# A change to a kernel

A Trainium2 kernel in raw Bass. Each change is traced through the code before it is run; then its result is given, and at the end why.

## The inputs

From the reference program:

~~~python
D_MODEL = 1024
BATCH = 1
SEQ = 256
DEPTH = 2
GRID_W = 64
CTX_LEN = 256
ROPE_BASE = 10000.0
LN_EPS = 1e-5
DEEPNORM_ALPHA = (2 * DEPTH) ** 0.25
DEEPNORM_BETA = (8 * DEPTH) ** -0.25
N_EVEN = (DEPTH + 1) // 2
N_ODD = DEPTH // 2
H_A = 4
DK_A = D_MODEL // 8
DV_A = D_MODEL // 8
CHUNK_A = 128
RET_EXP_FWD = 5.0
RET_EXP_BWD = 5.5
H_B = 4
DK_B = D_MODEL // 16
DV_B = D_MODEL // 8
GLA_RANK = 16
GLA_TAU = 16.0
CHUNK_B = 64
AB_SPLITS = (H_A * DK_A, H_A * DK_A, H_A * DV_A, H_A * DV_A,
             H_B * DK_B, H_B * DK_B, H_B * DV_B, H_B * DV_B, GLA_RANK, GLA_RANK)
AB_IN = sum(AB_SPLITS)
AB_OUT = H_A * DV_A + H_B * DV_B
H_C = 8
DH_C = D_MODEL // 16
DV_C = 2 * DH_C
Q_BLOCK = 128
C_SPLITS = (H_C * 2 * DH_C, H_C * 2 * DH_C, H_C * DV_C)
C_IN = sum(C_SPLITS)
C_OUT = H_C * DV_C
LAMBDA_STD = 0.1
N_GROUPS = 4
EXPERTS_PER_GROUP = 8
N_EXPERTS = N_GROUPS * EXPERTS_PER_GROUP
TOP_K_EXPERT = 2
D_EXPERT = D_MODEL // 2
MOE_BLOCK = 128
N_ODD_2 = DEPTH // 2
def setup_inputs(seed=0):
    out = dict(first_inputs(seed))
    for name, value in second_inputs(seed + 1).items():
        if name != "x":
            out[name + "_2"] = value
    return out
def setup_inputs(seed=0):
    import zlib
    import numpy as np
    out = dict(_drawn_inputs(seed))
    spreads = {}
    factors = {'ada_b': 7.418,
     'ln1_b': 3.44,
     'ln2_b': 3.356,
     'ab_w_lr_f': 7.678,
     'ab_b_lr_f': 24.279,
     'ab_w_lr_b': 6.684,
     'ab_b_lr_b': 8.0,
     'ab_gn_a': 8.0,
     'ab_gn_b': 8.0,
     'c_lq1': 7.359,
     'c_lk1': 6.981,
     'c_lq2': 8.0,
     'c_lk2': 6.637,
     'c_subln_g': 8.0,
     'moe_b_grp': 8.0,
     'moe_b_rexp': 8.0,
     'ctx_2': 4.907,
     'a_q_ln_g_2': 8.0,
     'a_kv_ln_g_2': 8.0,
     'a_w_uq_2': 2.962,
     'a_w_uk_2': 3.304,
     'a_q_norm_g_2': 8.0,
     'a_k_norm_g_2': 8.0,
     'b_conf_dw_b_2': 8.0,
     'b_conf_ln_g_2': 42.873,
     'b_conf_ln_b_2': 119.047,
     'norm2_g_2': 5.653}
    for name, (base, spread) in spreads.items():
        noise = np.random.default_rng([zlib.crc32(name.encode()), seed]).standard_normal(out[name].shape)
        drawn = base * np.exp(spread * noise) if base else spread * noise
        out[name] = jnp.asarray(drawn.astype(out[name].dtype))
    for name, factor in factors.items():
        out[name] = (out[name] * factor).astype(out[name].dtype)
    return out
~~~

## The kernel

This version passes the check below. Parts that the changes do not touch are left out, as marked.

~~~python
from contextlib import ExitStack
import math
import numpy as np
import concourse.bass as bass
# ... lines 5 to 10 stand in the diff
AX_X = mybir.AxisListType.X
P = 128
D = 1024
KT = D // P
SEQ = 256
T = 2 * SEQ
# ... lines 17 to 23 stand in the diff
NG, EPG = 4, 8
# ... lines 25 to 30 stand in the diff
    tok = np.arange(SEQ)
    inv = 10000.0 ** (-np.arange(quarter, dtype=np.float64) / quarter)
    row, col = (tok // 64)[:, None] * inv, (tok % 64)[:, None] * inv
# ... lines 34 to 76 left out
class Count:
    def __init__(self, sem):
        self.sem, self.base, self.total = sem, 0, 0
    def up(self, times=1):
        self.total += times
        return self.sem
    def at(self, k):
        return self.base + k
def dims(ap, *free):
    return bass.AP(tensor=ap.tensor, offset=ap.offset, ap=[list(ap.ap[0])] + [list(f) for f in free])
def rows_to_all(ap_row, n):
    return bass.AP(tensor=ap_row.tensor, offset=ap_row.offset, ap=[[0, P], [1, n]])
def build_program(nc, I, out, debug=None):
# ... lines 90 to 92 left out
class Program:
    def __init__(self, nc, ctx, I, out, debug):
        self.nc, self.I, self.out, self.debug = nc, I, out, debug
# ... lines 96 to 102 left out
        self.bank = [ctx.enter_context(nc.psum_tensor(f"bank{i}", [P, 512], F32)) for i in range(8)]
# ... lines 104 to 106 left out
        self.actT = sb("actT", KT * T)
# ... lines 108 to 110 left out
        self.stat = sb("stat", 512)
        self.pw = sb("pw", 64)
        self.arena = sb("arena", ARENA)
        self.ident = self.misc[:, 0:P]
        self.before = self.misc[:, P:2 * P]
        self.ones = self.misc[:, 2 * P:3 * P]
        self.iota = self.misc[:, 3 * P:4 * P]
# ... lines 118 to 122 left out
        self.act_done = count("act_done")
        self.dve_done = count("dve_done")
        self.pool_done = count("pool_done")
        self.params_in = count("params_in")
        self.dve_chain = count("dve_chain")
        self.act_chain = count("act_chain")
        self.pool_chain = count("pool_chain")
# ... lines 130 to 136 stand in the diff
        self.sent = 0
        self.used = 0
    def stage(self):
        for c in self.counts:
            c.base = c.total
        return self.nc.Block(no_gpsimd_drain=True)
    def linker(self, eng, chain):
        def link(ins):
            ins.then_inc(chain.up(), 1)
            eng.wait_ge(chain.sem, chain.total)
# ... lines 147 to 157 left out
        _, k, n = self.W[i]
        s = i % R
        return self.ring[:, s * SLOT:s * SLOT + k * n].rearrange("p (k n) -> p k n", k=k)
    def feed(self, sp, upto):
        while self.sent < min(upto, len(self.W)):
            i = self.sent
            if i >= R:
                sem, value = self.freed[i - R]
                sp.wait_ge(sem, value)
            sp.dma_start(self.slot(i), self.W[i][0]).then_inc(self.loaded[i % R], 16)
# ... lines 168 to 170 left out
    def frees(self, w, c):
        self.freed[w] = (c.sem, c.total)
# ... lines 173 to 175 left out
    def A(self, off, n):
        assert off + n <= ARENA, (off, n)
        return self.arena[:, off:off + n]
# ... lines 179 to 182 left out
        for ci, (ns, tiles, _) in enumerate(chunks):
# ... lines 184 to 217 left out
            def _(sp):
                self.feed(sp, self.used + R)
            if params:
                @block.gpsimd
                def _(pool):
                    self.load_params(pool, params)
# ... lines 224 to 242 left out
    def st_transpose(self, src, nt, put, prep=None, nb=KT, bw=P, scale=1.0):
        nc = self.nc
        G = -(-nb // 4)
# ... lines 246 to 262 left out
            def _(act):
                for n in range(0, len(groups), 2):
                    dst, bank = taken(act, n)
                    nc.scalar.activation(dst, bank, ACT.Copy, scale=scale)
# ... lines 267 to 314 left out
    def st_add_norm(self, y, nt, i_gate, g_row, b_row, buf, finish=None):
# ... lines 316 to 318 left out
            def _(pool):
                self.load_params(pool, [(buf[:, 0:D], rows_to_all(g_row, D)), (buf[:, D:2 * D], rows_to_all(b_row, D))])
                self.rstd(pool, nt, self.dve_done.at(1))
# ... lines 322 to 347 left out
            def _(dve):
                for half, v in enumerate(cvecs):
                    ins = nc.vector.tensor_copy(dims(self.scx[:, 64 * half:], [P, KT], [1, 64]),
                                                dims(self.cols[:, 8 * v:], [1, KT], [0, 64]))
                ins.then_inc(self.dve_done.up(), 1)
# ... lines 353 to 358 left out
        nc, I = self.nc, self.I
# ... lines 360 to 362 left out
            def _(sp):
                self.feed(sp, R)
# ... lines 365 to 376 left out
            def _(act):
                act.wait_ge(self.params_in.sem, self.params_in.at(64))
                nc.scalar.activation(self.stat[:, 0:32], self.cols[:, 0:32], ACT.Silu).then_inc(self.act_done.up(), 1)
                act.wait_ge(self.act_done.sem, self.act_done.at(1))
                nc.scalar.activation(self.cols[:, 0:32], self.stat[:, 0:32], ACT.Copy)
    def rope(self, link, view, n, step, width, quarter, cos, sin, tmp):
# ... lines 383 to 386 left out
        for k in range(2):
            part = lambda ap, s, off: dims(ap[:, off * quarter:], [s, n], [2 * quarter, m], [1, quarter])
# ... lines 389 to 392 left out
    def mixer_ab(self):
        nc, I = self.nc, self.I
        O, VA, G, QKB, VB, LRT, QBT, XX = 0, 4096, 6144, 10240, 12288, 14336, 14848, 16896
        A = self.A
# ... lines 397 to 400 left out
        def dest(c, t):
            off = [O + t * D, O + t * D + 512, VA + t * 512, G + t * D, QKB + t * 512, VB + t * 512,
# ... lines 403 to 409 left out
            def _(pool):
                self.load_params(pool, [(A(rope_at, 512).rearrange("p (t n) -> p t n", t=2),
                                         I["k_rope_a"].rearrange("(t p) n -> p t n", p=P))])
# ... lines 413 to 428 left out
            def _(sp):
                self.feed(sp, self.used + R)
# ... lines 431 to 447 left out
        with self.stage() as block:
            @block.gpsimd
            def _(pool):
                self.load_params(pool, [(A(TAB[2 * i], 2048), I["k_ret"][:, 2048 * i:2048 * (i + 1)]) for i in range(2)])
# ... lines 452 to 459 left out
            def att(h, n, j, t):
                off = 1536 * (h % 2) + 512 * n + SEQ * j + P * t
# ... lines 462 to 479 left out
                    mm.then_inc(self.sem["mix_done"].up(), 1)
            @block.vector
            def _(dve):
                dve.wait_ge(self.params_in.sem, self.params_in.at(32))
                for h in range(4):
                    dve.wait_ge(self.pe_done.sem, self.pe_done.at(h + 1))
                    if h >= 2:
                        dve.wait_ge(self.sem["mix_done"].sem, self.sem["mix_done"].at(h - 1))
                    for n in range(3):
                        off = 1536 * (h % 2) + 512 * n
# ... lines 490 to 493 left out
            def _(act):
                for h in range(4):
                    act.wait_ge(self.sem["mix_done"].sem, self.sem["mix_done"].at(h + 1))
                    nc.scalar.activation(dims(A(O + h * P, 1), [D, 4], [1, P]), self.bank[6 + h % 2][:, :],
                                         ACT.Copy).then_inc(self.act_done.up(), 1)
# ... lines 499 to 511 left out
            def _(pe):
                pe.wait_ge(self.params_in.sem, self.params_in.at(80))
                for t in range(4):
                    nc.tensor.matmul(self.bank[t][:, :], self.arena[0:32, LRT + t * P:LRT + (t + 1) * P],
                                     wlr(slice(0, 32), 0, 512), start=True, stop=True).then_inc(self.pe_done.up(), 1)
# ... lines 517 to 529 left out
            def _(act):
                act.wait_ge(self.dve_done.sem, self.dve_done.at(1))
                nc.scalar.activation(self.actT[:, 0:2048], self.actT[:, 0:2048], ACT.Exp, scale=-1.0).then_inc(self.act_done.up(), 1)
                act.wait_ge(self.act_done.sem, self.act_done.at(1))
                nc.scalar.activation(self.actT[:, 0:2048], self.actT[:, 0:2048], ACT.Ln, bias=1.0).then_inc(self.act_done.up(), 1)
# ... lines 535 to 541 left out
            def _(pool):
                self.load_params(pool, [(A(GN, 512), rows_to_all(I["ab_gn_a"][0], 512)), (A(GN + 512, 512), rows_to_all(I["ab_gn_b"][0], 512))])
                self.rstd(pool, 32, self.dve_done.at(1))
            @block.scalar
            def _(act):
                nc.scalar.activation(A(XX + 1024, 4096), A(G, 4096), ACT.Silu).then_inc(self.act_done.up(), 1)
# ... lines 548 to 572 left out
    def gla_pair(self, pair, at):
        nc, A = self.nc, self.A
        QT, KTb = at["QBT"] + pair * T, at["QBT"] + 2 * T + pair * T
        LA, GT, QD, KD, KTT, KTOK = at["LA"], at["GT"], at["QD"], at["KD"], at["KTT"], at["KTOK"]
        actT = self.actT
# ... lines 578 to 580 left out
        with self.stage() as block:
# ... lines 582 to 609 left out
            def _(dve):
                for n in range(6):
                    dve.wait_ge(self.act_done.sem, self.act_done.at(n + 1))
# ... lines 613 to 662 left out
        with self.stage() as block:
            @block.tensor
            def _(pe):
                for h in range(2):
                    for t in range(4):
                        bank, col = self.bank[2 * h + t // 2], t % 2 * P
# ... lines 669 to 687 left out
        I = self.I
# ... lines 689 to 692 left out
    def expert_sources(self, layer, e):
        I, H = self.I, DE // 2
        pick = lambda w: w[layer][bass.ds(e, 1), :, :]
        cols = lambda w, c: pick(w)[:, :, c * H:(c + 1) * H].rearrange("o (k p) n -> p (o k) n", p=P)
        rows = lambda w, c: pick(w)[:, c * H:(c + 1) * H, :].rearrange("o (k p) n -> p (o k) n", p=P)
        g, u, d = I["moe_w_gate"], I["moe_w_up"], I["moe_w_down"]
        return [(cols(g, 0), KT, H), (cols(g, 1), KT, H), (cols(u, 0), KT, H), (cols(u, 1), KT, H),
# ... lines 700 to 708 stand in the diff
        L, GL, GM, GI, GF, GE, ES, EM, EI, EF = [W0 + 160 * i for i in range(10)]
        TMP, C1, V = W0 + 1600, W0 + 1800, W0 + 1900
        self.OV = W0 + 2000
        X = AX_X
        with self.stage() as block:
            @block.gpsimd
            def _(pool):
                self.load_params(pool, [
# ... lines 717 to 728 stand in the diff
                for t in range(nt):
                    for k in range(KT):
                        mm = nc.tensor.matmul(self.bank[t][:, 0:36], tok(t, k), A(WR + 36 * k, 36), start=(k == 0), stop=(k == KT - 1))
# ... lines 732 to 739 left out
            def _(dve):
# ... lines 741 to 755 left out
                V_.tensor_tensor(dims(A(GE, 1), [4, nt], [1, NG]), dims(A(L, 1), [36, nt], [1, NG]),
                                 dims(A(GM, 1), [8, nt], [0, NG]), ALU.subtract).then_inc(self.dve_done.up(), 1)
# ... lines 758 to 771 left out
                V_.tensor_tensor(A(V, nt), dims(A(EM + 1, 1), [8, nt]), dims(A(EM, 1), [8, nt]), ALU.subtract).then_inc(self.dve_done.up(), 1)
# ... lines 773 to 778 left out
                for t in range(nt):
# ... lines 780 to 786 stand in the diff
                link(V_.reciprocal(A(C1, nt), A(C1, nt)))
# ... lines 788 to 800 left out
                for t in range(nt):
                    ins = V_.scalar_tensor_tensor(dims(A(RS + t, 1), [nt, NE]), self.bank[4][:, NE * t:NE * (t + 1)], 1.0,
                                                  A(M + NE * t, NE), ALU.add, ALU.mult)
# ... lines 804 to 813 stand in the diff
        PAIRS = NE // 2
        bank = self.bank
        def per_turn(name, n):
# ... lines 817 to 834 stand in the diff
            @block.tensor
            def _(pe):
                pe.wait_ge(self.dve_done.sem, self.dve_done.at(1))
                gather(0).then_inc(sm["gather_done"].up(), 1)
            @block.scalar
            def _(act):
                act.wait_ge(sm["gather_done"].sem, sm["gather_done"].at(1))
                nc.scalar.activation(xs(0), bank[2][:, :], ACT.Copy).then_inc(sm["xs_ready"].up(), 1)
        with self.stage() as block:
            gateup_done, b_gu = per_turn("gateup_done", 2)
# ... lines 845 to 850 stand in the diff
            ys_ready, b_ys = per_turn("ys_ready", 2)
            h_ready, b_h = per_turn("h_ready", 2)
            pick_ready, b_pk = per_turn("pick_ready", 2)
# ... lines 854 to 857 left out
            def slot_free(sp, j, e):
                if j == 3:
                    sp.wait_ge(gateup_done, e + b_gu + 1)
                elif j == 5:
                    sp.wait_ge(down_done, e + b_dn + 1)
                else:
                    sp.wait_ge(used4, e * 4 + (base_w + 1 + min(j, 3)))
# ... lines 865 to 881 left out
            def _(pe):
                def piece(j, i, p):
# ... lines 884 to 886 left out
                    _, k, n = self.expert_slots[j]
# ... lines 888 to 900 stand in the diff
                        for half in range(2):
                            for f in range(2):
                                mm = nc.tensor.matmul(bank[4 + half][64 * i:64 * i + 64, :], A(HT + 256 * i + S * (2 * j + f), S),
# ... lines 904 to 906 left out
                with pe.Fori(0, PAIRS) as p:
                    pe.wait_ge(xs_ready, p * 2 + b_xs)
# ... lines 909 to 911 left out
                    for n in range(2 * nt):
                        t, half = n // 2, n % 2
                        if n >= 2:
# ... lines 915 to 923 stand in the diff
                    pe.wait_ge(weigh_ready, p + (b_we + 1))
                    pe.wait_ge(added, p * (2 * nt) + (b_ad + 2 * nt))
# ... lines 926 to 943 stand in the diff
                    for half in range(2):
                        ins = nc.scalar.activation(self.arena[rows, YS + half * 512:YS + half * 512 + 512], bank[4 + half][rows, :], ACT.Copy)
# ... lines 946 to 963 stand in the diff
                    pick(2 * p + 1, 1).then_inc(pick_ready, 1)
# ... lines 965 to 974 left out
                    pick(2 * p + 2, 0).then_inc(pick_ready, 1)
                    h(1, p)
                    dve.wait_ge(turned, p + (b_tu + 1))
                    nc.vector.tensor_copy(A(Q, P * nt), bank[6][:, 0:P * nt]).then_inc(turn_out, 1)
        with self.stage() as block:
            @block.tensor
            def _(pe):
                for n in range(2 * nt):
                    nc.tensor.matmul(bank[n][:, :], A(Q + n // 2 * P, P), A(YS + n % 2 * 512, 512),
                                     start=True, stop=True).then_inc(self.pe_done.up(), 1)
            @block.vector
            def _(dve):
                for n in range(2 * nt):
                    dve.wait_ge(self.pe_done.sem, self.pe_done.at(n + 1))
                    y = A(Y + n * 512, 512)
                    nc.vector.tensor_tensor(y, y, bank[n][:, :], ALU.add)
        self.overflow(layer, nt)
        self.st_add_norm(y_t, nt, 5, I["ln2_g"][layer], I["ln2_b"][layer], A(YS, 2048))
    def overflow_tables(self, link, nt):
        nc, A, V_ = self.nc, self.A, self.nc.vector
        n_ob = self.n_overflow(nt)
        CNT, NB, CUM, EID, OFF, FIN = [self.OV + 32 * i for i in range(6)]
# ... lines 997 to 1013 left out
        self.OFF, self.FIN = OFF, FIN
    def n_overflow(self, nt):
# ... lines 1016 to 1025 stand in the diff
        def expert(eng, ob):
            return eng.value_load(A(FIN + 1, n_ob)[0:1, bass.ds(ob, 1)].bitcast(I32), min_val=0, max_val=NE - 1)
        with self.stage() as block:
            @block.sync
            def _(sp):
                there = blocks(sp)
                with sp.Fori(0, n_ob) as ob:
                    with sp.If(there > ob):
                        e = expert(sp, ob)
                        for j, (src, k, n) in enumerate(self.expert_sources(layer, e)):
# ... lines 1036 to 1060 stand in the diff
            @block.scalar
            def _(act):
# ... lines 1063 to 1075 stand in the diff
            @block.tensor
            def _(pe):
                there = blocks(pe)
# ... lines 1079 to 1104 stand in the diff
                            for half in range(2):
                                for f in range(2):
                                    mm = nc.tensor.matmul(bank[4 + half][0:64, :], A(HT + S * (2 * j + f), S), w[:, f, half * 512:(half + 1) * 512],
                                                          start=(j == 0 and f == 0), stop=(j == 1 and f == 1))
# ... lines 1109 to 1117 stand in the diff
            sm[k] for k in ("score_done", "max_done", "exp_done", "mix_done", "turned", "aT_ready", "o_done", "o_out"))
        prob = lambda i, c: A(P0 + (i % 2) * 1024 + c * 512, 512)
# ... lines 1120 to 1124 left out
        with self.stage() as block:
            @block.tensor
            def _(pe):
                def scores(i):
# ... lines 1129 to 1133 left out
                    mm.then_inc(score_done.up(), 1)
                def turn(i):
                    pe.wait_ge(mix_done.sem, mix_done.at(i + 1))
                    if i >= 2:
                        pe.wait_ge(aT_ready.sem, aT_ready.at(i - 1))
# ... lines 1139 to 1141 left out
                def values(i):
                    pe.wait_ge(aT_ready.sem, aT_ready.at(i + 1))
                    if i >= 2:
                        pe.wait_ge(o_out.sem, o_out.at(i - 1))
# ... lines 1146 to 1148 left out
                    mm.then_inc(o_done.up(), 1)
# ... lines 1150 to 1159 left out
            def _(dve):
                link = self.linker(dve, self.dve_chain)
                def maxima(i):
                    dve.wait_ge(score_done.sem, score_done.at(i + 1))
# ... lines 1164 to 1170 left out
                def mix(i):
                    dve.wait_ge(exp_done.sem, exp_done.at(i + 1))
                    if i >= 2:
                        dve.wait_ge(turned.sem, turned.at(i - 1))
                        dve.wait_ge(o_out.sem, o_out.at(i - 1))
                    rec = nc.vector.reciprocal(dims(small(i, REC), [1, ncomp]), dims(small(i, SUM), [1, ncomp]))
                    if ncomp == 1:
                        rec.then_inc(mix_done.up(), 1)
# ... lines 1179 to 1182 left out
                    nc.vector.scalar_tensor_tensor(mixed(i), prob(i, 0), small(i, REC), mixed(i), ALU.mult,
                                                   ALU.subtract).then_inc(mix_done.up(), 1)
# ... lines 1185 to 1190 left out
            def _(act):
                def exps(i):
                    act.wait_ge(max_done.sem, max_done.at(i + 1))
                    if i >= 2:
                        act.wait_ge(mix_done.sem, mix_done.at(i - 1))
# ... lines 1196 to 1200 left out
                def take_turned(i):
                    act.wait_ge(turned.sem, turned.at(i + 1))
                    if i >= 2:
                        act.wait_ge(o_done.sem, o_done.at(i - 1))
# ... lines 1205 to 1221 left out
            def _(pool):
                self.load_params(pool, [(buf[64 * (t % 2):64 * (t % 2) + 64, (t // 2) * D:(t // 2 + 1) * D],
                                         self.xres[0:64, t * D:(t + 1) * D]) for t in range(4)])
            @block.vector
            def _(dve):
                dve.wait_ge(self.params_in.sem, self.params_in.at(64))
                nc.vector.tensor_copy(self.xres[:, 0:2 * D], buf)
    def mixer_c(self):
        nc, I, A = self.nc, self.I, self.A
        QR, K, V, QT, KTT, O, XX = 0, 2048, 6144, 10240, 12288, 16384, 18432
# ... lines 1232 to 1242 left out
            def _(pool):
                self.load_params(pool, [(A(XX, 256).rearrange("p (t n) -> p t n", t=2), I["k_rope_c"].rearrange("(t p) n -> p t n", p=P))] +
                                 [(A(LQ + 512 * i, 512), rows_to_all(I[n][0].rearrange("h d -> (h d)"), 512))
                                  for i, n in enumerate(("c_lq1", "c_lk1", "c_lq2", "c_lk2"))])
# ... lines 1247 to 1263 left out
            def _(act):
                act.wait_ge(self.dve_done.sem, self.dve_done.at(1))
                nc.scalar.activation(A(LAM, 16), A(LAM, 16), ACT.Exp).then_inc(self.act_done.up(), 1)
# ... lines 1267 to 1277 left out
            def _(pool):
                self.load_params(pool, [(A(GN, D), rows_to_all(I["c_subln_g"][0], D))])
                self.rstd(pool, 16, self.dve_done.at(1))
# ... lines 1281 to 1295 left out
        nc, A = self.nc, self.A
        with self.stage() as block:
            @block.gpsimd
            def _(pool):
                self.load_params(pool, [(A(G, D), rows_to_all(g_row, D))])
                self.rstd(pool, nt, self.dve_done.at(1))
# ... lines 1302 to 1327 left out
        nc, A = self.nc, self.A
# ... lines 1329 to 1331 left out
            def _(pool):
                self.load_params(pool, [(A(G, width), rows_to_all(g_row, width))])
                self.rstd(pool, n, self.dve_done.at(1))
# ... lines 1335 to 1342 left out
    def mixer_mla(self):
        nc, I, A = self.nc, self.I, self.A
        CQ, KV, UF, CQT, CKT, QM, KM, VM = 0, 768, 1920, 2944, 3712, 4736, 6272, 9344
        QT, KTT, FT, O, XX = 11392, 13440, 17536, 19584, 20608
        Z = 0
        with self.stage() as block:
            @block.gpsimd
            def _(pool):
                self.load_params(pool, [(self.arena[0:64, Z + t * D:Z + (t + 1) * D],
                                         self.xres[64 * (t % 2):64 * (t % 2) + 64, (t // 2) * D:(t // 2 + 1) * D]) for t in range(4)] +
                    [(self.arena[64:128, Z:Z + 4 * D].rearrange("p (t d) -> p t d", t=4), I["ctx_2"][0].rearrange("(t p) d -> p t d", p=64))])
                pool.wait_ge(self.params_in.sem, self.params_in.at(80))
# ... lines 1355 to 1369 left out
            def _(dve):
                for t in range(4):
                    nc.vector.tensor_copy(dims(A(KM + 768 * t, 1), [96, 8], [1, 64]), dims(A(XX + 512 * t, 1), [64, 8], [1, 64]))
                    nc.vector.tensor_copy(dims(A(KM + 768 * t + 64, 1), [96, 8], [1, 32]), dims(A(KV + 288 * t + 256, 1), [0, 8], [1, 32]))
# ... lines 1374 to 1378 left out
            def _(pool):
                self.load_params(pool, [(A(XX, 128).rearrange("p (t n) -> p t n", t=2), I["k_rope_m"].rearrange("(t p) n -> p t n", p=P)),
                                        (A(DT, 1024), I["k_dft_tok"]), (A(DC, 256), I["k_dft_ch"])])
# ... lines 1382 to 1421 left out
    def plan_ffn(self, l):
        I, H = self.I, 256
# ... lines 1424 to 1430 left out
    def ffn(self, l):
        nc, I, A, bank, sm = self.nc, self.I, self.A, self.bank, self.sem
        Z, SG, H, TMP = 0, 2048, 3072, 4096
# ... lines 1434 to 1437 left out
        gateup_done, silu_done, h_ready, down_done = (sm[k] for k in ("gateup_done", "silu_done", "h_ready", "down_done"))
        with self.stage() as block:
# ... lines 1440 to 1474 left out
            def _(sp):
                self.feed(sp, self.used + R)
            @block.scalar
            def _(act):
                for j in range(n):
                    act.wait_ge(gateup_done.sem, gateup_done.at(j + 1))
                    if j >= 2:
                        act.wait_ge(h_ready.sem, h_ready.at(j - 1))
                    nc.scalar.activation(A(SG + 512 * (j % 2), 512), bank[2 * (j % 2)][:, :], ACT.Silu).then_inc(silu_done.up(), 1)
            @block.vector
            def _(dve):
                link = self.linker(dve, self.dve_chain)
                for j in range(n):
                    dve.wait_ge(silu_done.sem, silu_done.at(j + 1))
                    if j >= 2:
                        dve.wait_ge(down_done.sem, down_done.at(j - 1))
                    nc.vector.tensor_tensor(A(H + 512 * (j % 2), 512), A(SG + 512 * (j % 2), 512), bank[2 * (j % 2) + 1][:, :],
                                            ALU.mult).then_inc(h_ready.up(), 1)
# ... lines 1493 to 1497 left out
    def mixer_conv(self):
        nc, I, A, bank, actT = self.nc, self.I, self.A, self.bank, self.actT
        U, CB, SB_, CV, XC, SQ, RW, PC = 2048, 7168, 8400, 9600, 10624, 11648, 12672, 13200
# ... lines 1501 to 1505 left out
        with self.stage() as block:
# ... lines 1507 to 1527 left out
            def _(sp):
                self.feed(sp, self.used + R)
# ... lines 1530 to 1538 left out
            def _(act):
                for j in range(0, 10, 2):
                    act.wait_ge(self.pe_done.sem, self.pe_done.at(j + 1))
                    nc.scalar.activation(A(U + 512 * j, 512), bank[j % 6][:, :], ACT.Sigmoid if j == 2 else ACT.Copy).then_inc(self.act_done.up(), 1)
# ... lines 1543 to 1552 left out
        with self.stage() as block:
            @block.vector
            def _(dve):
# ... lines 1556 to 1563 left out
                for tap in range(31):
                    for c in range(4):
                        acc, x = A(CV + SEQ * c, SEQ), A(CB + CW * c + tap, SEQ)
# ... lines 1567 to 1574 stand in the diff
                        acc, x = A(SQ + SEQ * c, SEQ), A(SB_ + SW * c + tap, SEQ)
# ... lines 1576 to 1585 left out
                dve.wait_ge(self.pe_done.sem, self.pe_done.at(2))
# ... lines 1587 to 1593 stand in the diff
                for n, src in enumerate((CV, SQ)):
                    pe.wait_ge(self.dve_done.sem, self.dve_done.at(n + 1))
# ... lines 1596 to 1607 stand in the diff
        self.st_linear(lambda m, k: actT[:, k * T + m * P:k * T + m * P + P], [(2, [0, 1], 512)] * 2,
# ... lines 1609 to 1611 left out
        I = self.I
# ... lines 1613 to 1663 left out
    def store(self, nt):
        nc = self.nc
        with self.stage() as block:
            @block.sync
            def _(sp):
                rows = self.out[0] if not self.debug else self.out
                sp.dma_start(rows.rearrange("(t p) d -> p t d", p=P), self.xres[:, 0:nt * D].rearrange("p (t d) -> p t d", t=nt)).then_inc(self.sem["stored"].up(16), 16)
                sp.wait_ge(self.sem["stored"].sem, self.sem["stored"].at(16))
# ... lines 1672 to 1676 left out
    I = {n: nc.dram_tensor(n, a.shape, mybir.dt.from_np(a.dtype), kind="ExternalInput").ap() for n, a in arrays.items()}
# ... lines 1678 to 1681 left out
~~~

## The check

Each version is built for the chip and then run in the instruction-level simulator with its race detector on. The run must end, and the outputs must be finite and agree with the reference within bounds. A version can fail by a data race, a semaphore race, a deadlock, NaN or inf, wrong values, a read of memory that it has not written, or a refusal by the build. The simulator fills memory that was never written with NaN and refuses most reads of bytes that still belong to an earlier tile.

## Change 1, to the kernel above

~~~diff
--- before.py
+++ after.py
@@ -5,6 +5,7 @@
 from concourse import mybir
 from concourse.alu_op_type import AluOpType as ALU
 F32 = mybir.dt.float32
+BF16 = mybir.dt.bfloat16
 I32 = mybir.dt.int32
 U32 = mybir.dt.uint32
 ACT = mybir.ActivationFunctionType
@@ -17,7 +18,7 @@
 R = 6
 SLOT = 2048
 ARENA = 24192
-OVW = 15872
+OVW = 18176
 ALPHA = 4.0 ** 0.25
 LN_EPS = 1e-5
 RMS_EPS = 1e-6
@@ -25,6 +26,8 @@
 NE = NG * EPG
 DE = 512
 S = 64
+ZP = 4096
+MOE_BUFFERS = (10240, 11264, 11776, 12288, 12544, 13568, 14080, 14592, 15104, 15236)
 D_FF = 2816
 LAM_INIT = 0.8 - 0.6 * math.exp(-0.3)
 def rope_tables(head, quarter):
@@ -130,7 +133,7 @@
         self.sem = {n: count(n) for n in (
             "gateup_done", "silu_done", "h_ready", "gather_done", "xs_ready", "down_done", "pick_ready",
             "weigh_ready", "turned", "turn_out", "ys_ready", "sum_done", "added", "exp_done", "max_done",
-            "score_done", "mix_done", "aT_ready", "o_out", "o_done", "stored", "ov_loaded")}
+            "score_done", "h_turned", "hT_ready", "mix_done", "aT_ready", "o_out", "o_done", "stored", "ov_loaded")}
         self.ov = [([ctx.enter_context(nc.semaphore(f"ov{l}_weights{j}")) for j in range(6)],
                     *(ctx.enter_context(nc.semaphore(f"ov{l}_{n}")) for n in ("pe", "act", "dve"))) for l in range(2)]
         self.W = []
@@ -700,9 +703,11 @@
                 (rows(d, 0), 2, D), (rows(d, 1), 2, D)]
     def moe(self, layer, nt):
         nc, I, A, misc = self.nc, self.I, self.A, self.misc
-        Z, Y, YS, Q, PW, PK, XS, SG, HT = 0, 4096, 8192, 9216, 9728, 10240, 10752, 11776, 12288
-        RS, WT, WR, BL, M, W0 = 12800, 12932, 13100, 13400, 13440, 13568
+        Z, Y = 0, 0
+        YS, Q, PW, PK, XS, SG, HH, HT, RS, WT = MOE_BUFFERS
+        WR, BL, M, W0 = WT + 168, WT + 468, WT + 508, WT + 636
         z_t, y_t = (lambda t: A(Z + t * D, D)), (lambda t: A(Y + t * D, D))
+        part = lambda i: A(ZP + 2048 * i, nt * 512).bitcast(BF16)
         self.st_transpose(z_t, nt, self.put_pure, self.modulated(z_t, 3))
         def tok(t, k):
             return self.actT[:, k * T + t * P:k * T + (t + 1) * P]
@@ -717,12 +722,19 @@
                     (A(WR, 288).rearrange("p (k n) -> p k n", k=KT)[:, :, 0:NG], I["moe_w_grp"][layer].rearrange("(k p) n -> p k n", p=P)),
                     (A(WR, 288).rearrange("p (k n) -> p k n", k=KT)[:, :, NG:36], I["moe_w_rexp"][layer].rearrange("(k p) n -> p k n", p=P)),
                     (A(BL, NG), rows_to_all(I["moe_b_grp"][layer], NG)), (A(BL + NG, NE), rows_to_all(I["moe_b_rexp"][layer], NE))])
-            @block.scalar
-            def _(act):
+                pool.wait_ge(self.act_done.sem, self.act_done.at(1))
+                nc.gpsimd.tensor_tensor(A(Z, D * nt), A(Z, D * nt), part(0), ALU.subtract).then_inc(self.pool_done.up(), 1)
+                pool.wait_ge(self.act_done.sem, self.act_done.at(4))
+                nc.gpsimd.tensor_tensor(part(2), A(Z, D * nt), part(1), ALU.subtract).then_inc(self.pool_done.up(), 1)
+            @block.scalar
+            def _(act):
+                nc.scalar.activation(part(0), A(Z, D * nt), ACT.Copy).then_inc(self.act_done.up(), 1)
                 act.wait_ge(self.dve_done.sem, self.dve_done.at(1))
                 nc.scalar.activation(A(GE, 4 * nt), A(GE, 4 * nt), ACT.Exp).then_inc(self.act_done.up(), 1)
                 act.wait_ge(self.dve_done.sem, self.dve_done.at(2))
                 nc.scalar.activation(A(V, nt), A(V, nt), ACT.Exp).then_inc(self.act_done.up(), 1)
+                act.wait_ge(self.pool_done.sem, self.pool_done.at(1))
+                nc.scalar.activation(part(1), A(Z, D * nt), ACT.Copy).then_inc(self.act_done.up(), 1)
             @block.tensor
             def _(pe):
                 pe.wait_ge(self.params_in.sem, self.params_in.at(64))
@@ -780,7 +792,7 @@
                     ins = V_.tensor_tensor(dims(A(M + NE * t, 1), [EPG, NG], [1, EPG]), dims(A(GI + 4 * t, 1), [1, NG], [0, EPG]),
                                            dims(A(EM + 8 * t, 1), [0, NG], [1, EPG]), ALU.mult)
                 ins.then_inc(self.dve_done.up(), 1)
-                dve.wait_ge(self.act_done.sem, self.act_done.at(2))
+                dve.wait_ge(self.act_done.sem, self.act_done.at(3))
                 V_.tensor_reduce(A(C1, nt), dims(A(GE, 1), [4, nt], [1, NG]), X, ALU.add)
                 link(V_.tensor_scalar(A(C1 + 8, nt), A(V, nt), 1.0, None, ALU.add))
                 link(V_.tensor_tensor(A(C1, nt), A(C1, nt), A(C1 + 8, nt), ALU.mult))
@@ -804,10 +816,9 @@
                 link(ins)
                 link(V_.tensor_scalar(A(RS, NE * nt), A(RS, NE * nt), 1.0, None, ALU.subtract))
                 self.overflow_tables(link, nt)
-        pk = lambda i: A(PK + 256 * i, S * nt)
+        pk = lambda i: A(PK + 128 * i, 128).bitcast(BF16)[:, 0:S * nt]
         xs = lambda i: A(XS + 512 * i, 512)
-        xs_k = lambda i, k: A(XS + 512 * i + S * k, S)
-        sg, ht = (lambda i: A(SG + 256 * i, 256)), (lambda i: A(HT + 256 * i, 256))
+        rows_of = lambda off, i, n: self.arena[64 * i:64 * i + 64, off:off + n]
         sm = self.sem
         start = self.used
         base_w = self.weights_used.total
@@ -817,18 +828,16 @@
             sm[name].up(n * PAIRS)
             return sm[name].sem, sm[name].base
         def pick(e, i):
-            return nc.vector.tensor_tensor(dims(A(PK + 256 * i, 1), [S, nt], [1, S]), dims(self.iota, [0, nt], [1, S]),
+            return nc.vector.tensor_tensor(pk(i).rearrange("p (t s) -> p t s", t=nt), dims(self.iota, [0, nt], [1, S]),
                                            dims(A(RS, 33 * nt)[:, bass.ds(e * nt, nt)], [1, nt], [0, S]), ALU.is_equal)
         def gather(i):
-            for k in range(KT):
-                for t in range(nt):
-                    mm = nc.tensor.matmul(bank[2 + i][:, S * k:S * (k + 1)], z_t(t)[:, k * P:(k + 1) * P],
-                                          A(PK + 256 * i + S * t, S), start=(t == 0), stop=(t == nt - 1))
-            return mm
-        with self.stage() as block:
-            @block.vector
-            def _(dve):
+            return self.gather_slots(nt, part, pk(i))
+        with self.stage() as block:
+            @block.vector
+            def _(dve):
+                dve.wait_ge(self.pool_done.sem, self.pool_done.total)
                 nc.vector.memset(A(Y, D * nt), 0.0)
+                nc.vector.memset(A(HH, 512), 0.0)
                 nc.vector.memset(A(YS, D), 0.0).then_inc(sm["ys_ready"].up(), 1)
                 nc.vector.memset(A(Q, 512), 0.0).then_inc(sm["turn_out"].up(), 1)
                 pick(0, 0).then_inc(self.dve_done.up(), 1)
@@ -845,6 +854,8 @@
             down_done, b_dn = per_turn("down_done", 2)
             gather_done, b_ga = per_turn("gather_done", 2)
             turned, b_tu = per_turn("turned", 1)
+            h_turned, b_ht = per_turn("h_turned", 2)
+            hT_ready, b_hT = per_turn("hT_ready", 2)
             sum_done, b_su = per_turn("sum_done", 2 * nt)
             xs_ready, b_xs = per_turn("xs_ready", 2)
             silu_done, b_si = per_turn("silu_done", 2)
@@ -888,13 +899,13 @@
                     return self.ring[:, s * SLOT:(s + 1) * SLOT].rearrange("p (k n) -> p k n", k=k)
                 def gateup(i, p):
                     for j in range(4):
-                        w = piece(j, i, p)
-                        for f in range(2):
-                            col = 256 * (j // 2) + S * (2 * (j % 2) + f)
-                            for k in range(KT):
-                                mm = nc.tensor.matmul(bank[i][:, col:col + S], w[:, k, f * P:(f + 1) * P], xs_k(i, k),
-                                                      start=(k == 0), stop=(k == KT - 1))
+                        mm = self.gateup_piece(i, j, piece(j, i, p), XS + 512 * i)
                         mm.then_inc(used4 if j < 3 else gateup_done, 1)
+                def turn_h(i, p):
+                    pe.wait_ge(h_ready, p * 2 + (b_h + 1 + i))
+                    for f in range(4):
+                        mm = nc.tensor.transpose(bank[3][:, f * P:(f + 1) * P], A(HH + f * P, P), self.ident)
+                    mm.then_inc(h_turned, 1)
                 def down(i, p):
                     for j in range(2):
                         w = piece(4 + j, i, p)
@@ -915,9 +926,10 @@
                             pe.wait_ge(added, p * (2 * nt) + (b_ad + n - 1))
                         nc.tensor.matmul(bank[6 + half][:, :], A(Q + t * P, P), A(YS + half * 512, 512),
                                          start=True, stop=True).then_inc(sum_done, 1)
+                    turn_h(0, p)
                     pe.wait_ge(pick_ready, p * 2 + (b_pk + 1))
                     gather(1).then_inc(gather_done, 1)
-                    pe.wait_ge(h_ready, p * 2 + (b_h + 1))
+                    pe.wait_ge(hT_ready, p * 2 + (b_hT + 1))
                     down(0, p)
                     pe.wait_ge(xs_ready, p * 2 + (b_xs + 1))
                     gateup(1, p)
@@ -926,18 +938,23 @@
                     for t in range(nt):
                         mm = nc.tensor.transpose(bank[6][:, t * P:(t + 1) * P], A(PW + t * P, P), self.ident)
                     mm.then_inc(turned, 1)
+                    turn_h(1, p)
                     pe.wait_ge(pick_ready, p * 2 + (b_pk + 2))
                     gather(0).then_inc(gather_done, 1)
-                    pe.wait_ge(h_ready, p * 2 + (b_h + 2))
+                    pe.wait_ge(hT_ready, p * 2 + (b_hT + 2))
                     down(1, p)
             @block.scalar
             def _(act):
                 def silu(i, p):
                     act.wait_ge(gateup_done, p * 2 + (b_gu + 1 + i))
-                    nc.scalar.activation(sg(i), bank[i][:, 0:256], ACT.Silu).then_inc(silu_done, 1)
+                    nc.scalar.activation(rows_of(SG, i, 512), bank[0][64 * i:64 * i + 64, :], ACT.Silu).then_inc(silu_done, 1)
+                def take_h(i, p):
+                    act.wait_ge(h_turned, p * 2 + (b_ht + 1 + i))
+                    nc.scalar.activation(A(HT + 256 * i, 256).rearrange("p (f s) -> p f s", f=4),
+                                         dims(bank[3][:, S * i:], [P, 4], [1, S]), ACT.Copy).then_inc(hT_ready, 1)
                 def take_xs(i, p, n):
                     act.wait_ge(gather_done, p * 2 + (b_ga + n))
-                    nc.scalar.activation(xs(i), bank[2 + i][:, :], ACT.Copy).then_inc(xs_ready, 1)
+                    nc.scalar.activation(xs(i), bank[2][:, :], ACT.Copy).then_inc(xs_ready, 1)
                 def take_ys(i, p):
                     act.wait_ge(down_done, p * 2 + (b_dn + 1 + i))
                     rows = slice(64 * i, 64 * i + 64)
@@ -946,18 +963,21 @@
                     ins.then_inc(ys_ready, 1)
                 with act.Fori(0, PAIRS) as p:
                     silu(0, p)
+                    take_h(0, p)
                     take_xs(1, p, 1)
                     take_ys(0, p)
                     silu(1, p)
+                    take_h(1, p)
                     take_xs(0, p, 2)
                     take_ys(1, p)
             @block.vector
             def _(dve):
                 def h(i, p):
                     dve.wait_ge(silu_done, p * 2 + (b_si + 1 + i))
-                    nc.vector.tensor_tensor(ht(i), sg(i), bank[i][:, 256:512], ALU.mult).then_inc(h_ready, 1)
+                    nc.vector.tensor_tensor(rows_of(HH, i, 512), rows_of(SG, i, 512), bank[1][64 * i:64 * i + 64, :],
+                                            ALU.mult).then_inc(h_ready, 1)
                 def weigh(i, e):
-                    return nc.vector.tensor_tensor(dims(A(PW + S * i, 1), [P, nt], [1, S]), dims(A(PK + 256 * i, 1), [S, nt], [1, S]),
+                    return nc.vector.tensor_tensor(dims(A(PW + S * i, 1), [P, nt], [1, S]), pk(i).rearrange("p (t s) -> p t s", t=nt),
                                                    dims(A(WT, 33 * nt)[:, bass.ds(e * nt, nt)], [1, nt], [0, S]), ALU.mult)
                 with dve.Fori(0, PAIRS) as p:
                     dve.wait_ge(gather_done, p * 2 + b_ga)
@@ -1016,10 +1036,12 @@
         return 2 * nt * P // (S + 1)
     def overflow(self, layer, nt):
         nc, A, bank = self.nc, self.A, self.bank
-        Z, Y, YS, Q, PW, PK, XS, SG, HT, RS, WT = 0, 4096, 8192, 9216, 9728, 10240, 10752, 11776, 12288, 12800, 12932
+        YS, Q, PW, PK, XS, SG, HH, HT, RS, WT = MOE_BUFFERS
+        Y, pick = 0, A(PK, 128).bitcast(BF16)[:, 0:S * nt]
+        part = lambda i: A(ZP + 2048 * i, nt * 512).bitcast(BF16)
         OFF, FIN, n_ob = self.OFF, self.FIN, self.n_overflow(nt)
         ld, pe_ov, act_ov, dve_ov = self.ov[layer]
-        piece = lambda j: self.arena[:, OVW + (j % 4) * SLOT:OVW + (j % 4 + 1) * SLOT]
+        piece = lambda j: A(OVW + j % 4 * SLOT, SLOT) if j % 4 < 2 else self.actT[:, (j % 4 - 2) * SLOT:(j % 4 - 1) * SLOT]
         rank = lambda e: dims(A(RS, 33 * nt)[:, bass.ds(e * nt, nt)], [1, nt])
         def blocks(eng):
             return eng.value_load(A(FIN, 1)[0:1, :].bitcast(I32), min_val=0, max_val=n_ob)
@@ -1036,25 +1058,26 @@
                             if j == 0:
                                 sp.wait_ge(dve_ov, ob * 4 + 1)
                             if j == 4:
-                                sp.wait_ge(pe_ov, ob * 5 + 2)
+                                sp.wait_ge(pe_ov, ob * 6 + 2)
                             sp.dma_start(piece(j).rearrange("p (k n) -> p k n", k=k), src).then_inc(ld[j], 16)
             @block.vector
             def _(dve):
                 there = blocks(dve)
+                nc.vector.memset(A(PW, P * nt), 0.0)
                 with dve.Fori(0, n_ob) as ob:
                     with dve.If(there > ob):
                         e = expert(dve, ob)
-                        nc.vector.tensor_tensor(A(SG + 256, nt), rank(e), dims(A(OFF, n_ob)[:, bass.ds(ob, 1)], [0, nt]),
+                        nc.vector.tensor_tensor(A(PK + 128, nt), rank(e), dims(A(OFF, n_ob)[:, bass.ds(ob, 1)], [0, nt]),
                                                 ALU.subtract).then_inc(dve_ov, 1)
                         dve.wait_ge(dve_ov, ob * 4 + 1)
-                        nc.vector.tensor_tensor(dims(A(PK, 1), [S, nt], [1, S]), dims(self.iota, [0, nt], [1, S]),
-                                                dims(A(SG + 256, nt), [1, nt], [0, S]), ALU.is_equal).then_inc(dve_ov, 1)
+                        nc.vector.tensor_tensor(pick.rearrange("p (t s) -> p t s", t=nt), dims(self.iota, [0, nt], [1, S]),
+                                                dims(A(PK + 128, nt), [1, nt], [0, S]), ALU.is_equal).then_inc(dve_ov, 1)
                         dve.wait_ge(dve_ov, ob * 4 + 2)
-                        nc.vector.tensor_tensor(dims(A(PW, 1), [P, nt], [1, S]), dims(A(PK, 1), [S, nt], [1, S]),
+                        nc.vector.tensor_tensor(dims(A(PW, 1), [P, nt], [1, S]), pick.rearrange("p (t s) -> p t s", t=nt),
                                                 dims(A(WT, 33 * nt)[:, bass.ds(e * nt, nt)], [1, nt], [0, S]), ALU.mult).then_inc(dve_ov, 1)
                         dve.wait_ge(act_ov, ob * 4 + 2)
-                        nc.vector.tensor_tensor(A(HT, 256), A(SG, 256), bank[0][:, 256:512], ALU.mult).then_inc(dve_ov, 1)
-                        dve.wait_ge(pe_ov, ob * 5 + 5)
+                        nc.vector.tensor_tensor(self.arena[0:64, HH:HH + 512], self.arena[0:64, SG:SG + 512], bank[1][0:64, :], ALU.mult).then_inc(dve_ov, 1)
+                        dve.wait_ge(pe_ov, ob * 6 + 6)
                         for n in range(2 * nt):
                             y = A(Y + n * 512, 512)
                             nc.vector.tensor_tensor(y, y, bank[n][:, :], ALU.add)
@@ -1063,13 +1086,16 @@
                 there = blocks(act)
                 with act.Fori(0, n_ob) as ob:
                     with act.If(there > ob):
-                        act.wait_ge(pe_ov, ob * 5 + 1)
+                        act.wait_ge(pe_ov, ob * 6 + 1)
                         nc.scalar.activation(A(XS, 512), bank[2][:, :], ACT.Copy).then_inc(act_ov, 1)
-                        act.wait_ge(pe_ov, ob * 5 + 2)
-                        nc.scalar.activation(A(SG, 256), bank[0][:, 0:256], ACT.Silu).then_inc(act_ov, 1)
-                        act.wait_ge(pe_ov, ob * 5 + 3)
-                        nc.scalar.activation(self.arena[0:64, Q:Q + P * nt], bank[6][0:64, 0:P * nt], ACT.Copy).then_inc(act_ov, 1)
-                        act.wait_ge(pe_ov, ob * 5 + 4)
+                        act.wait_ge(pe_ov, ob * 6 + 2)
+                        nc.scalar.activation(self.arena[0:64, SG:SG + 512], bank[0][0:64, :], ACT.Silu).then_inc(act_ov, 1)
+                        act.wait_ge(pe_ov, ob * 6 + 3)
+                        nc.scalar.activation(A(Q, P * nt), bank[6][:, 0:P * nt], ACT.Copy)
+                        act.wait_ge(pe_ov, ob * 6 + 4)
+                        nc.scalar.activation(A(HT, 256).rearrange("p (f s) -> p f s", f=4), dims(bank[3][:, 0:], [P, 4], [1, S]),
+                                             ACT.Copy).then_inc(act_ov, 1)
+                        act.wait_ge(pe_ov, ob * 6 + 5)
                         for half in range(2):
                             ins = nc.scalar.activation(self.arena[0:64, YS + half * 512:YS + half * 512 + 512], bank[4 + half][0:64, :], ACT.Copy)
                         ins.then_inc(act_ov, 1)
@@ -1079,26 +1105,21 @@
                 with pe.Fori(0, n_ob) as ob:
                     with pe.If(there > ob):
                         pe.wait_ge(dve_ov, ob * 4 + 2)
-                        for k in range(KT):
-                            for t in range(nt):
-                                mm = nc.tensor.matmul(bank[2][:, S * k:S * (k + 1)], A(Z + t * D + k * P, P), A(PK + S * t, S),
-                                                      start=(t == 0), stop=(t == nt - 1))
-                        mm.then_inc(pe_ov, 1)
+                        self.gather_slots(nt, part, pick).then_inc(pe_ov, 1)
                         pe.wait_ge(act_ov, ob * 4 + 1)
                         for j in range(4):
                             pe.wait_ge(ld[j], ob * 16 + 16)
-                            w = piece(j).rearrange("p (k n) -> p k n", k=KT)
-                            for f in range(2):
-                                col = 256 * (j // 2) + S * (2 * (j % 2) + f)
-                                for k in range(KT):
-                                    mm = nc.tensor.matmul(bank[0][:, col:col + S], w[:, k, f * P:(f + 1) * P], A(XS + S * k, S),
-                                                          start=(k == 0), stop=(k == KT - 1))
+                            mm = self.gateup_piece(0, j, piece(j).rearrange("p (k n) -> p k n", k=KT), XS)
                         mm.then_inc(pe_ov, 1)
                         pe.wait_ge(dve_ov, ob * 4 + 3)
                         for t in range(nt):
                             mm = nc.tensor.transpose(bank[6][:, t * P:(t + 1) * P], A(PW + t * P, P), self.ident)
                         mm.then_inc(pe_ov, 1)
                         pe.wait_ge(dve_ov, ob * 4 + 4)
+                        for f in range(4):
+                            mm = nc.tensor.transpose(bank[3][:, f * P:(f + 1) * P], A(HH + f * P, P), self.ident)
+                        mm.then_inc(pe_ov, 1)
+                        pe.wait_ge(act_ov, ob * 4 + 3)
                         for j in range(2):
                             pe.wait_ge(ld[4 + j], ob * 16 + 16)
                             w = piece(4 + j).rearrange("p (k n) -> p k n", k=2)
@@ -1109,9 +1130,20 @@
                         mm.then_inc(pe_ov, 1)
                         pe.wait_ge(act_ov, ob * 4 + 4)
                         for n in range(2 * nt):
-                            mm = nc.tensor.matmul(bank[n][:, :], self.arena[0:64, Q + n // 2 * P:Q + n // 2 * P + P],
-                                                  self.arena[0:64, YS + n % 2 * 512:YS + n % 2 * 512 + 512], start=True, stop=True)
+                            mm = nc.tensor.matmul(bank[n][:, :], A(Q + n // 2 * P, P), A(YS + n % 2 * 512, 512), start=True, stop=True)
                         mm.then_inc(pe_ov, 1)
+    def gather_slots(self, nt, part, pick):
+        for k in range(KT):
+            for n in range(3 * nt):
+                i, t = n % 3, n // 3
+                mm = self.nc.tensor.matmul(self.bank[2][:, S * k:S * (k + 1)], part(i)[:, t * D + k * P:t * D + (k + 1) * P],
+                                           pick[:, S * t:S * (t + 1)], start=(n == 0), stop=(n == 3 * nt - 1))
+        return mm
+    def gateup_piece(self, i, j, w, xs):
+        for k in range(KT):
+            mm = self.nc.tensor.matmul(self.bank[j // 2][64 * i:64 * i + 64, 256 * (j % 2):256 * (j % 2) + 256],
+                                       self.A(xs + S * k, S), w[:, k, :], start=(k == 0), stop=(k == KT - 1))
+        return mm
     def st_attention(self, n, ncomp, operands, value, scale, dv, out_at, P0, lam=None):
         nc, A, sm, bank = self.nc, self.A, self.sem, self.bank
         score_done, max_done, exp_done, mix_done, turned, aT_ready, o_done, o_out = (
@@ -1567,8 +1599,6 @@
                         ins = V_.tensor_scalar(acc, x, par(c, 0), par(c, 34), ALU.mult, ALU.add) if tap == 0 else \
                             V_.scalar_tensor_tensor(acc, x, par(c, tap), acc, ALU.mult, ALU.add)
                     link(ins)
-                V_.engine_nop
-                V_.tensor_copy(self.stat[:, 0:1], self.stat[:, 0:1]) if False else None
                 V_.memset(self.stat[:, 0:1], 0.0).then_inc(self.dve_done.up(), 1)
                 for tap in range(3):
                     for c in range(4):
@@ -1587,7 +1617,8 @@
                 for b in range(2):
                     ins = V_.tensor_scalar(A(CV + 512 * b, 512), bank[2 + b][:, :], RMS_EPS, None, ALU.add)
                 ins.then_inc(self.dve_done.up(), 1)
-                dve.wait_ge(self.pool_done.sem, self.pool_done.at(1))
+                dve.wait_ge(self.act_done.sem, self.act_done.at(1))
+                link(V_.reciprocal(A(CV, 1024), A(CV, 1024)))
                 V_.tensor_tensor(A(XC, 1024), A(XC, 1024), A(CV, 1024), ALU.mult).then_inc(self.dve_done.up(), 1)
             @block.tensor
             def _(pe):
@@ -1596,12 +1627,10 @@
                     for b in range(2):
                         mm = nc.tensor.matmul(bank[2 * n + b][:, :], self.mean_of, A(src + 512 * b, 512), start=True, stop=True)
                     mm.then_inc(self.pe_done.up(), 1)
-            @block.gpsimd
-            def _(pool):
-                pool.wait_ge(self.dve_done.sem, self.dve_done.at(3))
-                nc.gpsimd.tensor_tensor(A(CV, 1024), A(CV, 1024), dims(self.pw[:, 0:], [0, 1024]), ALU.pow).then_inc(self.pool_done.up(), 1)
-            @block.scalar
-            def _(act):
+            @block.scalar
+            def _(act):
+                act.wait_ge(self.dve_done.sem, self.dve_done.at(3))
+                nc.scalar.activation(A(CV, 1024), A(CV, 1024), ACT.Sqrt).then_inc(self.act_done.up(), 1)
                 act.wait_ge(self.dve_done.sem, self.dve_done.at(4))
                 for c in range(4):
                     nc.scalar.activation(actT[:, c * T:c * T + SEQ], A(XC + SEQ * c, SEQ), ACT.Silu, bias=par(c, 36), scale=par(c, 35))
~~~

### Trace

1. Hunks in order.
 - BF16 is defined. OVW goes 15872 to 18176. ZP and MOE_BUFFERS are added.
 - Semaphores h_turned and hT_ready are added.
 - moe: Z and Y both at 0; part(i) is a bf16 view at 4096+2048i.
 - Router stage: two Pool subtracts and two ACT copies are added; the DVE wait moves from act_done 2 to 3.
 - pk is bf16, 128 words per half. The gather uses three parts. memset of HH is added, with a wait on pool_done.total.
 - Main loop: gateup writes rows 64i of banks 0 and 1; turn_h uses bank 3; take_h fills HT; both gathers use bank 2.
 - Overflow: weights in two arena slots and two actT slots, pe_ov in steps of 6, full 128-row final matmul.
 - Helpers gather_slots and gateup_piece.
 - Convolution: dead lines removed; Pool pow becomes ACT Sqrt plus DVE reciprocal.

2. Does the map overlap? With nt=4, Z/Y is 0..4096 and the parts are 4096..6144, ..8192, ..10240. YS 10240..11264, Q ..11776, PW ..12288, PK ..12544, XS ..13568, SG ..14080, HH ..14592, HT ..15104, RS ..15236 (132 = 33*4), WT 15236..15368. WR is 15404..15692, BL 15704..15740, M 15744..15872, W0 15872, OV 17872..18064. OVW starts at 18176 and two slots end at 22272, below 24192. The st_add_norm buffer A(YS, 2048) ends at 12288. Nothing live collides. actT is KT*T = 4096 wide, exactly two slots.

3. Router stage. ACT increments: part(0) gives 1, exp GE gives 2, exp V gives 3, part(1) gives 4. Pool waits for 1, writes Z - part(0), and gives pool_done 1; ACT waits for that before reading Z for part(1). Pool then waits for `act_done.at(4)` and writes part(2). All act_done increments come from one FIFO engine. DVE needs both exps and waits for 3. Any cycle? ACT needs dve_done 1 and 2, which need routing inputs only; Pool issues its parameter DMAs before its first wait. None in the printed lines. Other act_done waits in the omitted DVE lines cannot be checked; the old count had one wait for two exps.

4. Are the Pool operands legal? All are in SBUF, never PSUM. part has nt*512 words, hence nt*1024 bf16 elements, matching D*nt. In place on Z is an exact overlap. Numerically, z is split into bf16 head, bf16 of the remainder, and a last bf16 remainder, so roughly 24 bits survive; one-hot picks are exact in bf16.

5. Z becomes Y: can the memset of Y overtake Pool, given `no_gpsimd_drain=True`? The stage end would not stop it, but DVE does `dve.wait_ge(self.pool_done.sem, self.pool_done.total)`, and total already holds both ups. PE's gather(0) waits on dve_done after that, so part(2) reaches it ordered through DVE.

6. gather_slots, nt=4: n = 0..11 for each k; i = n%3, t = n//3. lhsT is part(i)[128 tokens, 128 features], rhs is pick[128, 64], both bf16; output is 64 columns of bank 2. start at n=0 clears bits over the bank, but each k group is finished before the next begins, so data of earlier columns stays. For nt=2, n ends at 5.

7. gateup_piece: stationary xs [128,64], moving w[:,k,:] [128,256], output [64,256] at rows 64i. j=0,1 fill gate columns 0..511 in bank 0; j=2,3 fill up in bank 1. Groups do not interleave. h is then rows 64i of HH, 512 wide. SG rows and bank 1 rows share the start partition.

8. Transposes. Bank 3 column f*128 + slot; take_h reads `dims(bank[3][:, S * i:], [P, 4], [1, S])`, so offset 64i with stride 128, into HT+256i as f*64+s. down reads S*(2*j+f): agrees. In trip 0, rows 64..127 of HH are read before h(1) writes them; `memset(A(HH, 512), 0.0)` covers these.

9. Single copies HH and bank 3: overwritten early? h(1,p) writes HH after silu(1), after gateup(1,p), issued behind turn_h(0,p); matmuls complete in program order. turn_h(1,p) writes bank 3 after hT_ready 2p+1 was awaited by PE. turn_h(0,p+1) comes after the wait for 2p+2. Trip 15 has the same shape, and no extra trip follows.

10. Banks 0 and 1 are now shared by i=0 and 1. gateup(1,p) follows the hT_ready wait, which implies take_h(0), h_ready(0) and silu(0), so both readers are done. gateup(0,p+1) likewise follows hT_ready 2p+2.

11. Bank 2 is shared. gather(1,p) follows the wait `xs_ready, p * 2 + b_xs`, so take_xs(0) is done. gather(0) at the end of the trip follows the wait for b_xs+1 before gateup(1). Closed by those two waits.

12. Deadlock in the new order? PE: gateup(0), sums, turn_h(0), gather(1), down(0), gateup(1), PW turn, turn_h(1), gather(0), down(1). ACT: silu0, take_h0, take_xs1, take_ys0, silu1, take_h1, take_xs0, take_ys1; the same sequence. DVE's h(1) precedes its wait for turned and needs only silu(1). h(0) sits in omitted lines 965 to 974. Were it behind a wait for gather(1), it would hang; printed lines show only the wait for gather_done p*2+b_ga, and pick(2p+2,0) touches pk(0), whose gather that wait already covers. No printed line calls for such a wait.

13. Overflow counts. pe_ov: gather 1, gateup 2, PW 3, HH 4, down 5, final 6. ACT waits 1..5; DVE waits for 6. act_ov: XS 1, SG 2, HT 3, YS 4; the Q copy precedes HT on the same FIFO engine. PE waits 1, 3, 4. dve_ov has 4 increments. For ob=1, SP waits dve_ov 5, which follows DVE's wait for pe_ov 6, so all slots are free; j=4 waits pe_ov 8, gateup done. The actT slots are last read by the router.

14. The final overflow matmul uses 128 rows. `memset(A(PW, P * nt), 0.0)` leaves columns 64..127 of each tile zero, so Q rows 64..127 are zero; YS rows there hold finite main-loop values. HH rows 64..127 are finite too, and their transposed columns are unused. The scratch PK+128 is outside pick's 128 words. The final matmul overwrites banks 0..7 after act_ov 4 and DVE's HH product, so every reader is done.

15. Convolution: dve_done 3, ACT Sqrt, act_done 1, reciprocal linked, multiply, dve_done 4. eps keeps the root positive. The removed Pool block had one pool_done increment, and its wait went with it. RAW on CV is linked. The increments on act_done come from ACT alone.

16. Weighing: no fault is met on the printed lines. The riskiest access is the memset of Y over Z while Pool may still read it, closed by the wait on pool_done.total. The residual risk is the unseen place of h(0) and act_done waits in omitted router lines. The forecast is a pass.

Verdict before the run: it passes the check (chance of passing: 86 in 100).

### Result

The version passed the check.

## Why change 1 passed

A near version failed with a data race:

~~~text
RaceCondition: Single-core race (core 0)
WRITE(arena) without proper synchronization with prior op READ(arena) which is Pool instruction #35, but this WRITE is only synchronized with Pool instructions through #34.
Prior Instruction I-2158 :  PL TensorTensor wait:S[act_done]>=42 out=[dt.bfloat16@arena_set+16384:[[48384, 128], [1, 4096]]] in=[dt.float32@arena_set:[[24192, 128], [1, 4096]], dt.bfloat16@arena_set+12288:[[48384, 128], [1, 4096]]] op=AluOpType.subtract 
Current Instruction I-2364 : DVE Memset out=[dt.float32@arena_set:[[24192, 128], [1, 4096]]] mode=Const constant=0 
~~~

From that version to this one:

~~~diff
--- before.py
+++ after.py
@@ -726,5 +726,5 @@
                 nc.gpsimd.tensor_tensor(A(Z, D * nt), A(Z, D * nt), part(0), ALU.subtract).then_inc(self.pool_done.up(), 1)
                 pool.wait_ge(self.act_done.sem, self.act_done.at(4))
-                nc.gpsimd.tensor_tensor(part(2), A(Z, D * nt), part(1), ALU.subtract)
+                nc.gpsimd.tensor_tensor(part(2), A(Z, D * nt), part(1), ALU.subtract).then_inc(self.pool_done.up(), 1)
             @block.scalar
             def _(act):
@@ -836,4 +836,5 @@
             @block.vector
             def _(dve):
+                dve.wait_ge(self.pool_done.sem, self.pool_done.total)
                 nc.vector.memset(A(Y, D * nt), 0.0)
                 nc.vector.memset(A(HH, 512), 0.0)
~~~

The riskiest place is the reuse of Z as Y: `Z, Y = 0, 0`. Pool's second subtract still reads Z when the next stage's Vector memset of Y can begin.

The near version's message names that pair. The Pool instruction writes bf16 offset 16384, which is word 8192 and so `part(2)`. It reads offset 12288, which is word 6144 and so `part(1)`, and it reads Z at offset 0 after `act_done`>=42. The DVE memset covers the same words 0 to 4096 but is ordered only through Pool instruction 34, while the read is 35.

There the subtract had no increment and the Vector engine had no wait. Here `.then_inc(self.pool_done.up(), 1)` raises the total by the second subtract, and `dve.wait_ge(self.pool_done.sem, self.pool_done.total)` comes first in the Vector block.

`gather(0)` reads `part(2)` only after `dve_done`, so this wait orders it too.

The rule is in the overview skill page: engines run independently and only a semaphore orders them. The block ends with `no_gpsimd_drain=True`, and the near run shows that the stage change did not order the pair. Adding only one of the two lines was not run.

On a chip. No chip run of this version is shown, and a pass in the simulator leaves that open.

The trace in hindsight. The forecast was right. Step 5 decided it: it named the Pool read, the memset and the wait on `pool_done.total`, and the near run confirms the danger.
Recounted: WT+636 = 15872, OV at 17872 ends at 18064, two arena slots end at 22272, `pe_ov` rises by 6 and `dve_ov` and `act_ov` by 4 each per block.
Step 3 (other `act_done` waits) and step 12 (place of `h(0)`) rested on left-out lines; step 13's last router read of actT did so in part. The pass settles in the simulator that these give no race and no deadlock on the inputs run.

To carry over. When a change lets a buffer be cleared for reuse in the stage after a Pool instruction reads it, and the block between them ends with `no_gpsimd_drain=True`, check that a semaphore increment shows this last Pool read complete and that the clearing engine waits for the increment before its first write.
